# A change to a kernel

A Trainium2 kernel in raw Bass. Each change is traced through the code before it is run; then its result is given, and at the end why.

## The inputs

From the reference program:

~~~python
D_MODEL = 1024
BATCH = 1
SEQ = 512
DEPTH = 1
D_CONV = D_MODEL
CONV_WIDTH = 3
N_HEADS = 16
HEAD_DIM = 64
D_ATTN = N_HEADS * HEAD_DIM
ATTN_PATTERNS = ((128, 1), (512, 4), (2048, 16))
QB = 128
IN_COLS = 4 * D_CONV + 4 * D_ATTN + 2 * D_MODEL
EPS = 1e-6
NEG_INF = -1e30
FORCE_SCORE = 1e9
ROPE_THETA = 500000.0
Q_BLOCK = 128
A_HEADS = 8
A_KV_HEADS = 2
A_HEAD_DIM = 64
A_ROPE_DIM = A_HEAD_DIM // 4
CMP_LEN = 32
CMP_STRIDE = 16
CMP_HIDDEN = 256
SLC_LEN = 64
SLC_TOPK = 16
WINDOW = 512
A_WIDTH = A_HEADS * A_HEAD_DIM
A_KV_WIDTH = A_KV_HEADS * A_HEAD_DIM
B_HEADS = 8
Q_LORA = 256
KV_LORA = 128
B_NOPE = 64
B_ROPE = 32
B_V = 64
B_QK = B_NOPE + B_ROPE
B_WIDTH = B_HEADS * B_V
MIX_WIDTH = A_WIDTH + B_WIDTH
IN_SIZES = (A_WIDTH, A_KV_WIDTH, A_KV_WIDTH, A_KV_WIDTH, A_KV_WIDTH, A_KV_WIDTH, A_KV_WIDTH,
            3 * A_HEADS, Q_LORA, KV_LORA, B_ROPE)
IN_WIDTH = sum(IN_SIZES)
P_HEADS = 8
N_KEYS = 128
N_EXPERTS = N_KEYS * N_KEYS
P_KEY_DIM = 256
P_TOPK = 16
def setup_inputs(seed=0):
    out = dict(first_inputs(seed))
    for name, value in second_inputs(seed + 1).items():
        if name != "x":
            out[name + "_2"] = value
    return out
def setup_inputs(seed=0):
    import zlib
    import numpy as np
    out = dict(_drawn_inputs(seed))
    spreads = {}
    factors = {'norm_g': 3.433,
     'b_merge': 8.0,
     'norm1_gain_2': 3.031,
     'nsa_q_gain_2': 8.0,
     'nsa_kc_gain_2': 8.0,
     'nsa_ks_gain_2': 8.0,
     'nsa_kw_gain_2': 8.0,
     'mla_q_lora_gain_2': 5.789,
     'mla_kv_lora_gain_2': 5.125,
     'mla_q_gain_2': 6.065,
     'mla_k_gain_2': 5.643,
     'out_gain_a_2': 5.417,
     'out_gain_b_2': 5.332,
     'norm2_gain_2': 8.0,
     'peer_w_q_2': 5.375,
     'peer_sub_keys_2': 5.353,
     'peer_u_2': 5.925,
     'peer_v_2': 5.339}
    for name, (base, spread) in spreads.items():
        noise = np.random.default_rng([zlib.crc32(name.encode()), seed]).standard_normal(out[name].shape)
        drawn = base * np.exp(spread * noise) if base else spread * noise
        out[name] = __import__('jax').numpy.asarray(drawn.astype(out[name].dtype))
    for name, factor in factors.items():
        out[name] = (out[name] * factor).astype(out[name].dtype)
    return out
~~~

## The kernel

This version passes the check below. Parts that the changes do not touch are left out, as marked.

~~~python
from contextlib import ExitStack
import concourse.bass as bass
import numpy as np
from concourse import mybir
F32 = mybir.dt.float32
F32R = mybir.dt.float32r
I32 = mybir.dt.int32
U32 = mybir.dt.uint32
ALU = mybir.AluOpType
ACT = mybir.ActivationFunctionType
AX = mybir.AxisListType.X
P = 128
T = 512
TT = T // P
D = 1024
KC = D // P
# ... lines 17 to 19 left out
J_A = 0
J_B = J_A + 64
J_C = J_B + 32
# ... lines 23 to 33 stand in the diff
CMP_LEN = 32
CMP_STRIDE = 16
QOFF = [0, 128, 384, 768]
# ... lines 37 to 43 left out
    parts, at = [], 0
# ... lines 45 to 67 left out
    put("iota", np.tile(np.arange(P), (P, 1)))
# ... lines 69 to 86 left out
CONSTS = _consts()
# ... lines 88 to 98 left out
class Job:
    def __init__(self, m, i=0, per=RING):
        assert per % RING == 0
        self.n = i * per + m
        self.turn = i * (per // RING) + m // RING
        self.slot = m % RING
        self.parts = (m, i, per)
    def ahead(self, by=AHEAD):
# ... lines 107 to 113 stand in the diff
            return ctx.enter_context(nc.semaphore(name))
        KB = 1024
        base = nc.sbuf_base if isinstance(nc.sbuf_base, int) else 0
        base = (base + 63) // 64 * 64
        def at(name, place, shape, dt=F32):
            return nc.alloc_sbuf_tensor_at(name, shape, dt, offset=base + int(place))
        ROW = 2 * KB
        raw = at("raw", 0, [P, RING, D])
        whi = at("whi", 16 * KB, [P, RING, D], F32R)
        wlo = at("wlo", 32 * KB, [P, RING, D], F32R)
        res = at("res", 48 * KB, [P, KC, T])
        act_hi = at("act_hi", 64 * KB, [P, KC, T], F32R)
        act_lo = at("act_lo", 80 * KB, [P, KC, T], F32R)
# ... lines 127 to 159 left out
        R = (place + 31) // 32 * 32
# ... lines 161 to 225 left out
        i16f = at("i16f", R + 82 * KB, [P, 16, 16])
        vals = at("vals", R + 83 * KB, [P, 8, 16])
        vci = at("vci", R + 83.5 * KB, [P, 8, 16], U32)
# ... lines 229 to 243 stand in the diff
            return con[rows, a:b] if cols is None else con[rows, a + cols.start:a + cols.stop]
        def g(name, j=0, rows=slice(0, P)):
            a = GAIN[name] + j
            return gain[rows, a:a + 1]
        ident, ones = k("ident"), k("ones")
        const_landed, x_landed = sem("const_landed"), sem("x_landed")
        raw_landed = [sem(f"raw_landed{i}") for i in range(RING)]
        hi_made = sem("hi_made")
        lo_made = sem("lo_made")
        job_done = sem("job_done")
        taken = [sem(f"taken{i}") for i in range(RING)]
        setup_done, halfb_made = sem("setup_done"), sem("halfb_made")
        sq_made, ssq_made, ms_made, rstd_made = (sem(s) for s in ("sq_made", "ssq_made", "ms_made", "rstd_made"))
        diag_made, row_made, normed, hi_act, lo_act = (sem(s) for s in ("diag_made", "row_made", "normed", "hi_act", "lo_act"))
        v_turned, vtok_copied = sem("v_turned"), sem("vtok_copied")
        bias_landed = [sem("bias_landed0"), sem("bias_landed1")]
        scores_made, scores_masked, negmax_made = sem("scores_made"), sem("scores_masked"), sem("negmax_made")
        probs_exp, inv_made, probs_scaled = sem("probs_exp"), sem("inv_made"), sem("probs_scaled")
        probs_turned, turned_copied, heads_mixed = sem("probs_turned"), sem("turned_copied"), sem("heads_mixed")
        conv_step, zc_tanh, za_tanh = sem("conv_step"), sem("zc_tanh"), sem("za_tanh")
# ... lines 264 to 269 stand in the diff
            if name not in NS:
                NS[name] = sem(name)
            return NS[name]
        def make_hi(act, j):
            act.wait_ge(raw_landed[j.slot], (j.turn + 1) * 16)
            act.wait_ge(job_done, j.n + 1)
            act.activation(whi[:, j.slot, :], raw[:, j.slot, :], ACT.Copy).then_inc(hi_made, 1)
        def make_lo(dve, j):
            dve.wait_ge(hi_made, j.n + 1)
            dve.tensor_tensor(wlo[:, j.slot, :], raw[:, j.slot, :], whi[:, j.slot, :].bitcast(F32),
                              ALU.subtract).then_inc(lo_made, 1)
        def multiply(pe, j, hi, lo, before=None):
            pe.wait_ge(lo_made, j.n + 1 + RING)
            pe.wait_ge(taken[j.slot], j.turn + 1)
            for kc in range(KC):
                w = slice(kc * P, (kc + 1) * P)
                wh, wl = whi[:, j.slot, w], wlo[:, j.slot, w]
                if before:
                    before(kc)
                pe.matmul(bank[j.slot][:, :], wh, hi[:, kc, :], start=(kc == 0), stop=False)
                pe.matmul(bank[j.slot][:, :], wh, lo[:, kc, :], start=False, stop=False)
                last = pe.matmul(bank[j.slot][:, :], wl, hi[:, kc, :], start=False, stop=(kc == KC - 1))
            last.then_inc(job_done, 1)
        def result_of(eng, j):
            eng.wait_ge(job_done, j.n + 1 + RING)
        def was_taken(eng, j):
            eng.wait_ge(taken[j.slot], j.turn + 2)
# ... lines 297 to 367 left out
        def turn_selection(pe, tt):
            pe.wait_ge(S("selected"), tt + 1)
            if tt:
                pe.wait_ge(S("sel_copied"), tt)
            for n in range(3):
                last = pe.transpose(bank[4][:, n * P:(n + 1) * P], sel[:, n, :, :].rearrange("p h k -> p (h k)"), ident)
            last.then_inc(S("sel_turned"), 1)
# ... lines 375 to 387 stand in the diff
            pool.dma_start(gain[:, :], gains).then_inc(const_landed, 16)
            pool.memset(neg_half[:, :], -0.5).then_inc(setup_done, 1)
            pool.memset(prod[:, 0:2], 0.0).then_inc(setup_done, 1)
            pool.wait_ge(setup_done, 2)
            pool.wait_ge(ms_made, 1)
            pool.tensor_tensor(rstd[:, 0:4], ms[:, 0:4], neg_half[:, 0:4], ALU.pow).then_inc(rstd_made, 1)
            with pool.Fori(0, KC) as c:
                for e in range(2):
                    pool.wait_ge(scores_masked, c * 8 + 1)
                    pool.dma_start(bias[:, e, :], alibi[bass.ds(c * 2 + e, 1), :, :]).then_inc(bias_landed[e], 16)
            pool.wait_ge(ms_made, 2)
            pool.tensor_tensor(rstd[:, 0:4], ms[:, 0:4], neg_half[:, 0:4], ALU.pow).then_inc(rstd_made, 1)
            pool.wait_ge(ms_made, 3)
            pool.tensor_tensor(rstd[:, 4:8], ms[:, 4:8], neg_half[:, 0:4], ALU.pow).then_inc(rstd_made, 1)
            def power(n_ms, n, rows=P, view=None):
                pool.wait_ge(ms_made, n_ms)
                view = view or (lambda t: t[0:rows, 0:n])
                pool.tensor_tensor(view(rstd), view(ms), view(neg_half), ALU.pow).then_inc(rstd_made, 1)
            pool.wait_ge(job_done, J_C + RING)
            pool.dma_start(pos_i[:, :], positions.broadcast_to((P, T))).then_inc(S("pos_landed"), 16)
            pool.dma_start(w2s[:, :, :, :], cmp_w2).then_inc(S("w2_landed"), 16)
            pool.wait_ge(job_done, J_D + 1 + RING)
# ... lines 410 to 415 left out
            power(8, 64)
            power(9, 8)
            power(10, 4)
# ... lines 419 to 436 stand in the diff
                for tt in range(TT):
                    for kc in range(n):
                        last = pe.matmul(bank[b][:, col + tt:col + tt + 1], squares[:, kc, tt * P:(tt + 1) * P],
                                         ones[:, 0:1], start=(kc == 0), stop=(kc == n - 1))
                return last
            def row_of(b, slot):
                for tt in range(TT):
                    last = pe.matmul(bank[b][:, tt * P:(tt + 1) * P], ones, diag[:, slot + tt, :],
                                     start=True, stop=True)
                return last
            pe.sem_inc(job_done, RING)
            pe.wait_ge(const_landed, 32)
            pe.wait_ge(sq_made, KC)
            sums_of_squares(4, 0, sq).then_inc(ssq_made, 1)
# ... lines 451 to 514 left out
            sums_of_squares(4, 4, sq2).then_inc(ssq_made, 1)
# ... lines 516 to 594 left out
            pe.matmul(bank[7][0:N_CMP, 96:98], kc_sq[:, :], halves, start=True, stop=True).then_inc(ssq_made, 1)
# ... lines 596 to 654 left out
            sums_of_squares(0, 4, sqo[:, 4:8, :], 4).then_inc(ssq_made, 1)
# ... lines 656 to 660 left out
            for m in range(8):
                multiply(pe, Job(J_E + m), act_hi, act_lo)
            pe.wait_ge(sq_made, 4 * KC)
            sums_of_squares(4, 0, sq).then_inc(ssq_made, 1)
            pe.wait_ge(diag_made, DIAG_O + 12)
            row_of(5, 0).then_inc(row_made, 1)
# ... lines 667 to 672 stand in the diff
                    for half in range(2):
                        last = pe.matmul(bank[7][:, tt * 8 + h:tt * 8 + h + 1],
# ... lines 675 to 716 stand in the diff
            for b in range(RING):
                act.sem_inc(taken[b], 1)
            act.sem_inc(turned_copied, 1)
            act.wait_ge(x_landed, 16)
            for kc in range(KC):
                act.activation(sq[:, kc, :], res[:, kc, :], ACT.Square).then_inc(sq_made, 1)
            for m in range(AHEAD):
                make_hi(act, Job(m))
            for kc in range(KC):
                act.wait_ge(normed, kc + 1)
                act.activation(act_hi[:, kc, :], hg[:, kc, :], ACT.Copy).then_inc(hi_act, 1)
# ... lines 728 to 733 left out
            def copy_turned(c, e):
                act.wait_ge(probs_turned, c * 8 + 4 * e + 2)
                act.activation(probT[:, 0, 0:256], bank[4][:, 0:256], ACT.Copy).then_inc(turned_copied, 1)
                act.activation(probT[:, 1, P:2 * P], bank[4][:, 256:384], ACT.Copy).then_inc(turned_copied, 1)
                for qt in (2, 3):
                    act.wait_ge(probs_turned, c * 8 + 4 * e + qt + 1)
                    act.activation(probT[:, 0:qt + 1, qt * P:(qt + 1) * P],
                                   bank[3 + qt][:, 0:QW[qt]].rearrange("p (k q) -> p k q", q=P),
                                   ACT.Copy).then_inc(turned_copied, 1)
            with act.Fori(0, KC) as c:
# ... lines 744 to 748 left out
                act.activation(qT[:, :], bank[0][:, :], ACT.Copy).then_inc(taken[0], 1)
                make_hi(act, J(2).ahead())
                result_of(act, J(1))
                act.activation(kT[:, :], bank[1][:, :], ACT.Copy).then_inc(taken[1], 1)
                make_hi(act, J(3).ahead())
                result_of(act, J(2))
                act.activation(vT[:, :], bank[2][:, :], ACT.Copy).then_inc(taken[2], 1)
# ... lines 756 to 758 left out
                act.activation(xc[:, :], bank[3][:, :], ACT.Copy).then_inc(taken[3], 1)
                act.wait_ge(v_turned, c + 1)
                act.activation(vtok[:, :, :], bank[7][:, :].rearrange("p (t v) -> p t v", t=TT),
                               ACT.Copy).then_inc(vtok_copied, 1)
# ... lines 763 to 772 left out
                act.activation(yc_hi[:, bass.ds(c, 1), :], conv[:, :], ACT.Copy).then_inc(ychi_made, 1)
# ... lines 774 to 776 left out
                act.activation(ya_hi[:, bass.ds(c, 1), :], sgate[:, :], ACT.Copy).then_inc(yahi_made, 1)
            with act.Fori(0, 4) as i:
                def J(m):
                    return Job(J_B + m, i, 8)
                for h in range(2):
# ... lines 782 to 784 left out
                    act.activation(tg[:, 0, :], bank[0][:, :], ACT.Tanh, scale=0.5,
                                   bias=half_b[:, bass.ds(i * 2 + h, 1)]).then_inc(taken[0], 1)
# ... lines 787 to 789 left out
                    act.activation(tg[:, 1, :], bank[2][:, :], ACT.Tanh, scale=0.5,
                                   bias=half_b[:, bass.ds(i * 2 + h + 8, 1)]).then_inc(taken[2], 1)
# ... lines 792 to 794 left out
            for m in range(8):
                make_hi(act, Job(J_C + m).ahead())
                was_taken(act, Job(J_C + m))
                act.activation(sq[:, m, :], res[:, m, :], ACT.Square).then_inc(sq_made, 1)
                act.wait_ge(hg_made, m + 1)
                act.activation(sq2[:, m, :], hg[:, m, :], ACT.Square).then_inc(sq_made, 1)
            for kc in range(KC):
                act.wait_ge(normed, KC + kc + 1)
                act.activation(act_hi[:, kc, :], hg[:, kc, :], ACT.Copy).then_inc(hi_act, 1)
            def copy(dst, src, sm, scale=1.0):
                act.activation(dst, src, ACT.Copy, scale=scale).then_inc(sm, 1)
# ... lines 806 to 845 left out
            for kv in range(2):
                act.wait_ge(S("hidden_made"), kv + 1)
                act.activation(hid[:, 2 * kv:2 * kv + 2, :], bank[kv][:, 0:4 * N_CMP].rearrange("p (h n) -> p h n", h=2),
                               ACT.Gelu_apprx_tanh).then_inc(S("hid_made"), 1)
# ... lines 850 to 920 left out
            for m in range(8):
                make_hi(act, Job(J_E + m).ahead())
                was_taken(act, Job(J_E + m))
                square(sq[:, m, :], res[:, m, :], sq_made)
            for c in range(8):
                act.wait_ge(normed, 3 * KC + c + 1)
                copy(act_hi[:, c, :], hg[:, c, :], hi_act)
            for m in range(16):
                j = Job(J_F + m)
                make_hi(act, j.ahead())
# ... lines 931 to 982 stand in the diff
        def _(dve):
            dve.sem_inc(lo_made, RING)
            dve.sem_inc(scores_masked, 1)
            dve.sem_inc(ya_made, 1)
            dve.sem_inc(mg_split, 1)
# ... lines 988 to 990 left out
            def make_ms(b, col, to, width, step):
                dve.tensor_scalar(ms[:, to:to + 4], bank[b][:, col:col + 4], 1.0 / width, EPS,
                                  ALU.mult, ALU.add).then_inc(ms_made, 1)
# ... lines 994 to 997 left out
            dve.wait_ge(ssq_made, 1)
# ... lines 999 to 1001 left out
            dve.wait_ge(rstd_made, 1)
# ... lines 1003 to 1007 left out
            for kc in range(KC):
                dve.wait_ge(hi_act, kc + 1)
                dve.tensor_tensor(act_lo[:, kc, :], hg[:, kc, :], act_hi[:, kc, :].bitcast(F32),
                                  ALU.subtract).then_inc(lo_act, 1)
# ... lines 1012 to 1034 left out
            with dve.Fori(0, KC) as c:
# ... lines 1036 to 1048 left out
                dve.tensor_tensor(prod[:, 2:T + 2], bank[0][:, :], xc[:, :], ALU.mult).then_inc(taken[0], 1)
# ... lines 1050 to 1053 left out
                dve.scalar_tensor_tensor(out=conv[:, :], in0=prod[:, 1:T + 1], scalar=tap(1), in1=conv[:, :],
                                         op0=ALU.mult, op1=ALU.add).then_inc(conv_step, 1)
                dve.wait_ge(conv_step, c * 3 + 2)
                dve.scalar_tensor_tensor(out=conv[:, :], in0=prod[:, 0:T], scalar=tap(0), in1=conv[:, :],
                                         op0=ALU.mult, op1=ALU.add).then_inc(conv_step, 1)
# ... lines 1059 to 1061 left out
                dve.tensor_tensor(conv[:, :], conv[:, :], bank[1][:, :], ALU.mult).then_inc(taken[1], 1)
                make_lo(dve, J(7).ahead())
                dve.wait_ge(zc_tanh, c + 1)
                dve.scalar_tensor_tensor(out=sgate[:, :], in0=sgate[:, :], scalar=1.0, in1=bank[2][:, :],
                                         op0=ALU.add, op1=ALU.mult).then_inc(taken[2], 1)
# ... lines 1067 to 1071 left out
                dve.tensor_tensor(yc_lo[:, bass.ds(c, 1), :], conv[:, :],
                                  yc_hi[:, bass.ds(c, 1), :].bitcast(F32), ALU.subtract).then_inc(y_split, 1)
# ... lines 1074 to 1234 left out
            dve.scalar_tensor_tensor(out=kcr[:, :], in0=kcr[:, :], scalar=g("kc"), in1=bank[3][:, 256:256 + N_CMP],
                                     op0=ALU.mult, op1=ALU.mult).then_inc(S("kc_normed"), 1)
# ... lines 1237 to 1337 left out
            dve.wait_ge(ssq_made, 5)
            dve.tensor_scalar(ms[:, 0:8], bank[0][:, 0:8], 1.0 / 512, EPS, ALU.mult, ALU.add).then_inc(ms_made, 1)
            dve.wait_ge(rstd_made, 7)
# ... lines 1341 to 1347 left out
            for c in range(8):
                dve.wait_ge(hi_act, 2 * KC + c + 1)
                dve.tensor_tensor(act_lo[:, c, :], o_a[:, c, :] if c < 4 else o_b[:, c - 4, :],
                                  act_hi[:, c, :].bitcast(F32), ALU.subtract).then_inc(lo_act, 1)
            for m in range(8):
# ... lines 1353 to 1355 left out
                dve.tensor_tensor(res[:, m, :], res[:, m, :], bank[j.slot][:, :], ALU.add).then_inc(taken[j.slot], 1)
            dve.wait_ge(ssq_made, 6)
            make_ms(4, 0, 0, D, 1)
            dve.wait_ge(rstd_made, 8)
            diagonals(0, 0)
            dve.wait_ge(row_made, 21)
            for c in range(KC):
                dve.scalar_tensor_tensor(out=hg[:, c, :], in0=res[:, c, :], scalar=g("norm2", c), in1=bank[5][:, :],
                                         op0=ALU.mult, op1=ALU.mult).then_inc(normed, 1)
            for c in range(KC):
                dve.wait_ge(hi_act, 3 * KC + c + 1)
                dve.tensor_tensor(act_lo[:, c, :], hg[:, c, :], act_hi[:, c, :].bitcast(F32),
# ... lines 1368 to 1373 stand in the diff
            step = S("route_step")
            def then(ins):
                q[0] += 1
                ins.then_inc(step, 1)
                dve.wait_ge(step, q[0])
            def mark(ins):
# ... lines 1380 to 1405 stand in the diff
                then(dve.tensor_tensor(cand[:, :, :, :], vv[:, :, 0, :].unsqueeze(3).broadcast_to((P, 8, 16, 16)),
                                       vv[:, :, 1, :].unsqueeze(2).broadcast_to((P, 8, 16, 16)), ALU.add))
                def flat(t, h):
                    return t[:, h, :, :].rearrange("p a b -> p (a b)")
# ... lines 1410 to 1422 stand in the diff
                    mark(dve.max_index(vci[:, h, 8:16], vals[:, h, 8:16], flat(crep, h)))
                dve.wait_ge(step, q[0])
# ... lines 1425 to 1430 stand in the diff
                                           caf[:, half, :, :].rearrange("p h k -> p (h k)").unsqueeze(2).broadcast_to((P, P, 16)),
                                           ALU.is_equal))
                    ii = i16f[:, :, :].rearrange("p (h a) k -> p h a k", a=2)[:, :, half, :]
                    then(dve.tensor_tensor(eq[:, :, :, :], eq[:, :, :, :],
# ... lines 1435 to 1482 stand in the diff
def lay_out(i):
    f = {k: np.asarray(v) for k, v in i.items()}
    w_in = _weights(f["w_in"][0])
    part = {n: w_in[8 * j:8 * j + 8] for j, n in enumerate("xc bg cg zc q k v za gc ga".split())}
    woc, woa, wo = (_weights(f[n][0]) for n in ("w_out_conv", "w_out_attn", "w_o"))
    a = np.stack([part[n] for n in "q k v xc cg bg zc za".split()], 1).reshape(64, P, D)
    b = np.stack([part["gc"], woc, part["ga"], woa], 1).reshape(32, P, D)
    w2 = f["w_in_2"][0]
    cut = np.cumsum([0, 512, 128, 128, 128, 128, 128, 128, 24, 256, 128, 32])
    q, kc, vc, ks, vs, kw, vw, gt, cq, ckv, kr = (w2[:, cut[j]:cut[j + 1]] for j in range(11))
    order = [h for c in range(4) for h in (c, c + 4)]
    qh = q.reshape(D, 8, 64)[:, order].reshape(D, 512)
    krg = np.zeros((D, P), w2.dtype)
    krg[:, 0:24] = gt
    krg[:, 64:96] = kr
    d = np.concatenate([cq, ckv, krg, kc[:, :64], vc[:, :64], kc[:, 64:], vc[:, 64:], ks, kw, vs, vw, qh], 1)
    wo2 = f["w_out_2"][0]
# ... lines 1500 to 1507 stand in the diff
    def put(name, v):
        gains[:v.shape[0], GAIN[name]:GAIN[name] + v.shape[1]] = v
# ... lines 1510 to 1512 left out
    put("conv_w", f["conv_w"][0].reshape(3, 8, P).transpose(2, 1, 0).reshape(P, 24))
    put("norm1", chunks(f["norm1_gain_2"][0]))
    for n, s in (("q", "nsa_q_gain_2"), ("kc", "nsa_kc_gain_2"), ("ks", "nsa_ks_gain_2"), ("kw", "nsa_kw_gain_2")):
# ... lines 1516 to 1530 left out
    return dict(
        tiles=tiles, x_t=f["x"][0].T.reshape(KC, P, T).transpose(1, 0, 2), consts=CONSTS, gains=gains,
# ... lines 1533 to 1535 left out
        sub_keys=f["peer_sub_keys_2"][0].transpose(3, 0, 1, 2).reshape(P, 16, P),
    )
def kernel(**inputs):
    import concourse.bacc as bacc
    from concourse.bass_utils import run_bass_kernel_spmd
    nc = bacc.Bacc("TRN2", target_bir_lowering=False, num_devices=1)
    arrays = {n: np.ascontiguousarray(a) for n, a in lay_out(inputs).items()}
# ... lines 1543 to 1550 stand in the diff
~~~

## The check

Each version is built for the chip and then run in the instruction-level simulator with its race detector on. The run must end, and the outputs must be finite and agree with the reference within bounds. A version can fail by a data race, a semaphore race, a deadlock, NaN or inf, wrong values, a read of memory that it has not written, or a refusal by the build. The simulator fills memory that was never written with NaN and refuses most reads of bytes that still belong to an earlier tile.

## Change 1, to the kernel above

~~~diff
--- before.py
+++ after.py
@@ -23,11 +23,15 @@
 J_D = J_C + 8
 J_E = J_D + 14
 J_F = J_E + 8
-J_P = J_F + 16
+J_U = J_F + 16
+J_V = J_U + P
 GROUPS = 16
 GJ = 8
-JOBS_G = 2 * GJ
-JOBS = J_P + GROUPS * JOBS_G
+JOBS = J_V + GROUPS * GJ
+U_FIRST = 4
+U_TILE = 11
+U_GATES = U_FIRST + TT * U_TILE
+U_REST = U_GATES + T // 16
 RING = 4
 AHEAD = 2
 N_CMP = 31
@@ -107,7 +111,7 @@
         m, i, per = self.parts
         return Job(m + by, i, per)
 def two_layer_kernel(nc, tiles, x_t, consts, gains, alibi, positions, cmp_w1, cmp_w2, w_uq, w_ukv,
-                     sub_keys, gates_dram, out):
+                     sub_keys, gates_dram, acts_dram, out):
     ctx = ExitStack()
     with ctx:
         def sem(name):
@@ -229,15 +233,15 @@
         ca = at("ca", R + 84 * KB, [P, 2, 8, 16], U32)
         caf = at("caf", R + 85 * KB, [P, 2, 8, 16])
         sel = at("sel", R + 86 * KB, [P, 3, 8, 16])
-        vsum = at("vsum", R + 87.5 * KB, [P, 2, 8])
-        selT = at("selT", R + 88 * KB, [P, 3, T])
-        hot = at("hot", R + 72 * KB, [P, 8, 2, P])
+        selT = at("selT", R + 87.5 * KB, [P, 3, T])
+        vsum = at("vsum", R + 93.5 * KB, [P, 2, 8])
+        hot = at("hot", R + 64 * KB, [P, 16, 2, P])
         stage = at("stage", R, [P, 2, P, 64])
         wg = at("wg", R, [P, 2, TT * 2, GJ, 64])
-        h_hi = at("h_hi", R + 32 * KB, [P, GJ, T], F32R)
-        h_lo = at("h_lo", R + 48 * KB, [P, GJ, T], F32R)
-        gelu = at("gelu", R + 64 * KB, [P, 2, T])
-        hf = at("hf", R + 68 * KB, [P, 2, T])
+        h_hi = at("h_hi", R + 32 * KB, [P, 2, GJ, T], F32R)
+        h_lo = at("h_lo", R + 64 * KB, [P, 2, GJ, T], F32R)
+        hf = at("hf", R + 64 * KB, [P, 2, GJ, T])
+        gelu = at("gelu", R + 93.75 * KB, [P, 4, T])
         bank = [ctx.enter_context(nc.psum_tensor(f"bank{i}", [P, T], F32)) for i in range(8)]
         def k(name, rows=slice(0, P), cols=None):
             a, b = CONST[name]
@@ -264,6 +268,7 @@
         yc_made, ya_made, ychi_made, yahi_made, y_split = (sem(s) for s in ("yc_made", "ya_made", "ychi_made", "yahi_made", "y_split"))
         merged, mghi_made, mg_split = sem("merged"), sem("mghi_made"), sem("mg_split")
         hg_made = sem("hg_made")
+        acts_stored = [sem(f"acts_stored{i}") for i in range(RING)]
         stored = sem("stored")
         NS = {}
         def S(name):
@@ -375,13 +380,24 @@
         block = ctx.enter_context(nc.Block())
         @block.sync
         def _(sp):
-            with sp.Fori(0, JOBS // RING) as i:
-                for s in range(RING):
-                    sp.wait_ge(lo_made, i * RING + s + 1)
-                    sp.dma_start(raw[:, s, :], tiles[i * RING + s, :, :]).then_inc(raw_landed[s], 16)
-            for m in range(JOBS // RING * RING, JOBS):
-                sp.wait_ge(lo_made, m + 1)
-                sp.dma_start(raw[:, m % RING, :], tiles[m, :, :]).then_inc(raw_landed[m % RING], 16)
+            def load(j):
+                sp.wait_ge(lo_made, j.n + 1)
+                sp.dma_start(raw[:, j.slot, :], tiles[j.n, :, :]).then_inc(raw_landed[j.slot], 16)
+            with sp.Fori(0, (J_U + 8) // RING) as i:
+                for m in range(RING):
+                    load(Job(m, i))
+            for m in range((J_U + 8) // RING * RING, J_U + 8):
+                load(Job(m))
+            with sp.Fori(0, P // RING) as i:
+                for m in range(RING):
+                    load(Job(J_U + 8 + m, i))
+                    j = Job(J_U + m, i)
+                    was_taken(sp, j)
+                    sp.dma_start(acts_dram[bass.ds(i * RING + m, 1), :, :], gelu[:, m, :])\
+                        .then_inc(acts_stored[m], 16)
+            with sp.Fori(0, (JOBS - J_V - 8) // RING) as i:
+                for m in range(RING):
+                    load(Job(J_V + 8 + m, i))
         @block.gpsimd
         def _(pool):
             pool.dma_start(con[:, :], consts).then_inc(const_landed, 16)
@@ -419,18 +435,29 @@
             pool.wait_ge(job_done, J_F + 1 + RING)
             pool.dma_start(subk[:, :, :], sub_keys).then_inc(S("subk_landed"), 16)
             power(11, 32)
-            pool.wait_ge(S("gates_stored0"), 16 * 5)
-            pool.wait_ge(S("gates_stored1"), 16 * 5)
             def load_gates(grp, slot):
                 pool.dma_start(wg[:, slot, :, :, :].rearrange("p b j t -> p b (j t)"),
                                gates_dram[:, :, bass.ds(grp * GJ, GJ), :].rearrange("b p j t -> p b (j t)"))\
                     .then_inc(S(f"wg_landed{slot}"), 16)
+            def load_acts(grp, slot):
+                pool.dma_start(hf[:, slot, :, :], acts_dram[bass.ds(grp * GJ, GJ), :, :].rearrange("j p t -> p j t"))\
+                    .then_inc(S(f"hf_landed{slot}"), 16)
+            pool.wait_ge(S("gates_stored0"), 16 * 5)
+            pool.wait_ge(S("gates_stored1"), 16 * 5)
             load_gates(0, 0)
             load_gates(1, 1)
+            for m in range(RING):
+                pool.wait_ge(acts_stored[m], 16 * 2)
+            load_acts(0, 0)
+            for m in range(RING):
+                pool.wait_ge(acts_stored[m], 16 * (P // RING))
+            load_acts(1, 1)
             with pool.Fori(0, GROUPS // 2 - 1) as g2:
                 for slot in range(2):
                     pool.wait_ge(S("gated"), g2 * 16 + 8 * (slot + 1))
                     load_gates(g2 * 2 + (2 + slot), slot)
+                    result_of(pool, Job(J_V + GJ * slot + GJ - 1, g2, 2 * GJ))
+                    load_acts(g2 * 2 + (2 + slot), slot)
         @block.tensor
         def _(pe):
             def sums_of_squares(b, col, squares, n=KC):
@@ -667,6 +694,9 @@
             pe.wait_ge(lo_act, 4 * KC)
             for m in range(16):
                 multiply(pe, Job(J_F + m), act_hi, act_lo)
+            def u_job(n):
+                multiply(pe, Job(J_U + n), act_hi, act_lo)
+            u_job(0)
             was_taken(pe, Job(J_F + 15))
             for h in range(8):
                 for tt in range(TT):
@@ -675,42 +705,54 @@
                                          sqf[:, 2 * h + half, tt * P:(tt + 1) * P], ones[:, 0:1],
                                          start=(half == 0), stop=(half == 1))
             last.then_inc(ssq_made, 1)
-            for m in range(12, 15):
-                was_taken(pe, Job(J_F + m))
-            pe.wait_ge(S("subk_landed"), 16)
-            for tt in range(TT):
-                if tt:
-                    pe.wait_ge(S("routes_scaled"), 8 * tt)
+            u_job(1)
+            def routes(tt):
                 for hc in range(16):
-                    last = pe.matmul(bank[hc // 4][:, (hc % 4) * P:(hc % 4 + 1) * P],
+                    last = pe.matmul(bank[4 + hc // 4][:, (hc % 4) * P:(hc % 4 + 1) * P],
                                      pq[:, hc, tt * P:(tt + 1) * P], subk[:, hc, :], start=True, stop=True)
                 last.then_inc(S("routes_made"), 1)
-                if tt:
-                    turn_selection(pe, tt - 1)
+            pe.wait_ge(S("subk_landed"), 16)
+            pe.wait_ge(ms_made, 11)
+            routes(0)
+            u_job(2)
+            u_job(3)
+            for tt in range(TT):
+                for m in range(U_TILE):
+                    u_job(U_FIRST + U_TILE * tt + m)
+                    if m == 2:
+                        pe.wait_ge(S("routes_scaled"), 8 * tt + 8)
+                        if tt:
+                            turn_selection(pe, tt - 1)
+                    if m == 4 and tt + 1 < TT:
+                        if tt:
+                            pe.wait_ge(S("sel_copied"), tt)
+                        routes(tt + 1)
             turn_selection(pe, TT - 1)
-            pe.wait_ge(S("routes_scaled"), 8 * TT)
-            pe.sem_inc(S("gates_made4"), 2)
+            pe.wait_ge(S("sel_copied"), TT)
+            pe.sem_inc(S("gates_made4"), 4)
             with pe.Fori(0, TT) as tile:
-                for buf in range(2):
-                    with pe.Fori(0, 4) as quarter:
-                        for grp in range(4):
-                            gi = tile * 32 + quarter * 4 + (buf * 16 + grp)
-                            pe.wait_ge(S("hot_made"), gi + 1)
-                            pe.wait_ge(S("gates_copied"), gi + 1)
-                            for x in range(4):
-                                slot = (grp % 2) * 4 + x
-                                last = pe.matmul(bank[grp][:, x * P:(x + 1) * P], hot[:, slot, 0, :],
-                                                 hot[:, slot, 1, :], start=True, stop=True)
-                            last.then_inc(S("gates_made4"), 1)
-            pe.wait_ge(S("gates_copied"), 128 + 4)
-            def group(grp):
-                for jj in range(GJ):
-                    multiply(pe, Job(J_P + jj, grp, JOBS_G), act_hi, act_lo)
-                for dc in range(KC):
-                    multiply(pe, Job(J_P + GJ + dc, grp, JOBS_G), h_hi, h_lo,
-                             lambda kc: dc == 0 and pe.wait_ge(S("h_split"), grp * GJ + kc + 1))
-            with pe.Fori(0, GROUPS) as grp:
-                group(grp)
+                for q in range(8):
+                    multiply(pe, Job(J_U + U_GATES + q, tile, 8), act_hi, act_lo)
+                    for grp in range(4):
+                        gi = tile * 32 + (q * 4 + grp)
+                        pe.wait_ge(S("hot_made"), gi + 1)
+                        pe.wait_ge(S("gates_copied"), gi + 1)
+                        for x in range(4):
+                            slot = grp * 4 + x
+                            last = pe.matmul(bank[4 + grp][:, x * P:(x + 1) * P], hot[:, slot, 0, :],
+                                             hot[:, slot, 1, :], start=True, stop=True)
+                        last.then_inc(S("gates_made4"), 1)
+            with pe.Fori(0, (P - U_REST) // RING) as i:
+                for m in range(RING):
+                    multiply(pe, Job(J_U + U_REST + m, i), act_hi, act_lo)
+            with pe.Fori(0, GROUPS // 2) as g2:
+                for slot in range(2):
+                    for dc in range(KC):
+                        def part_split(kc):
+                            if dc == 0:
+                                pe.wait_ge(S("h_split"), g2 * 16 + (8 * slot + kc + 1))
+                        multiply(pe, Job(J_V + GJ * slot + dc, g2, 2 * GJ), h_hi[:, slot, :, :],
+                                 h_lo[:, slot, :, :], part_split)
         @block.scalar
         def _(act):
             act.dma_start(res[:, :, :], x_t).then_inc(x_landed, 16)
@@ -931,52 +973,93 @@
                 result_of(act, j)
                 copy(pq[:, m, :], bank[j.slot][:, :], S("pq_copied"))
                 square(sqf[:, m, :], bank[j.slot][:, :], taken[j.slot])
-            act.wait_ge(rstd_made, 9)
-            for tt in range(TT):
+            def activation_of(j, turn):
+                act.wait_ge(acts_stored[(j.slot - J_U) % RING], turn * 16 + 16)
+                result_of(act, j)
+                act.activation(gelu[:, (j.slot - J_U) % RING, :], bank[j.slot][:, :],
+                               ACT.Gelu_apprx_tanh).then_inc(taken[j.slot], 1)
+            def u_job(n):
+                j = Job(J_U + n)
+                make_hi(act, j.ahead())
+                activation_of(j, n // RING)
+            def scale_routes(tt):
                 act.wait_ge(S("routes_made"), tt + 1)
                 if tt:
                     act.wait_ge(S("ssb_used"), tt)
                 for h in range(8):
                     act.activation(ssb[:, 2 * h:2 * h + 2, :],
-                                   bank[h // 2][:, (h % 2) * 256:(h % 2) * 256 + 256].rearrange("p (a n) -> p a n", a=2),
+                                   bank[4 + h // 2][:, (h % 2) * 256:(h % 2) * 256 + 256].rearrange("p (a n) -> p a n", a=2),
                                    ACT.Copy, scale=rstd[:, tt * 8 + h:tt * 8 + h + 1]).then_inc(S("routes_scaled"), 1)
-                act.wait_ge(S("vals_shifted"), tt + 1)
-                act.activation(sel[:, 2, :, :], sel[:, 2, :, :], ACT.Exp).then_inc(S("vals_exp"), 1)
+            def copy_selection(tt):
                 act.wait_ge(S("sel_turned"), tt + 1)
                 copy(selT[:, :, tt * P:(tt + 1) * P], bank[4][:, 0:3 * P].rearrange("p (n t) -> p n t", n=3),
                      S("sel_copied"))
+            for slot in range(RING):
+                act.sem_inc(acts_stored[slot], 16)
+            act.wait_ge(ssq_made, 7)
+            u_job(0)
+            u_job(1)
+            act.wait_ge(rstd_made, 9)
+            scale_routes(0)
+            u_job(2)
+            u_job(3)
+            for tt in range(TT):
+                for m in range(U_TILE):
+                    u_job(U_FIRST + U_TILE * tt + m)
+                    if m == 3 and tt:
+                        copy_selection(tt - 1)
+                    if m == 7 and tt + 1 < TT:
+                        scale_routes(tt + 1)
+                    if m == 8:
+                        act.wait_ge(S("vals_shifted"), tt + 1)
+                        act.activation(sel[:, 2, :, :], sel[:, 2, :, :], ACT.Exp).then_inc(S("vals_exp"), 1)
+            copy_selection(TT - 1)
             act.sem_inc(S("gates_copied"), 4)
             act.sem_inc(S("gates_stored0"), 16)
             act.sem_inc(S("gates_stored1"), 16)
             with act.Fori(0, TT) as tile:
-                for buf in range(2):
-                    act.wait_ge(S(f"gates_stored{buf}"), tile * 16 + 16)
-                    with act.Fori(0, 4) as quarter:
-                        for grp in range(4):
-                            gi = tile * 32 + quarter * 4 + (buf * 16 + grp)
-                            act.wait_ge(S("gates_made4"), gi + 3)
-                            act.activation(stage[:, buf, :, bass.ds(quarter * 16 + grp * 4, 4)].rearrange("p j t -> p t j"),
-                                           bank[grp][:, :].rearrange("p (t j) -> p t j", t=4),
-                                           ACT.Copy).then_inc(S("gates_copied"), 1)
-                    act.wait_ge(S("gates_copied"), tile * 32 + 16 * (buf + 1) + 4)
-                    act.dma_start(gates_dram[bass.ds(tile * 2 + buf, 1), :, :, :],
-                                  stage[:, buf, :, :]).then_inc(S(f"gates_stored{buf}"), 16)
-            def group(grp, last=False):
-                for m in range(JOBS_G):
-                    j = Job(J_P + m, grp, JOBS_G)
-                    if not (last and m + AHEAD >= JOBS_G):
+                for q in range(8):
+                    j = Job(J_U + U_GATES + q, tile, 8)
+                    make_hi(act, j.ahead())
+                    activation_of(j, tile * 2 + (U_GATES + q) // RING)
+                    buf = q // 4
+                    if q % 4 == 0:
+                        act.wait_ge(S(f"gates_stored{buf}"), tile * 16 + 16)
+                    for grp in range(4):
+                        gi = tile * 32 + (q * 4 + grp)
+                        act.wait_ge(S("gates_made4"), gi + 5)
+                        t = (q % 4) * 16 + grp * 4
+                        act.activation(stage[:, buf, :, t:t + 4].rearrange("p j t -> p t j"),
+                                       bank[4 + grp][:, :].rearrange("p (t j) -> p t j", t=4),
+                                       ACT.Copy).then_inc(S("gates_copied"), 1)
+                    if q % 4 == 3:
+                        act.wait_ge(S("gates_copied"), tile * 32 + (4 * q + 8))
+                        act.dma_start(gates_dram[bass.ds(tile * 2 + buf, 1), :, :, :],
+                                      stage[:, buf, :, :]).then_inc(S(f"gates_stored{buf}"), 16)
+            with act.Fori(0, (P - U_REST) // RING) as i:
+                for m in range(RING):
+                    j = Job(J_U + U_REST + m, i)
+                    make_hi(act, j.ahead())
+                    activation_of(j, i + (U_REST + m) // RING)
+            def weigh_hi(grp, slot, m):
+                act.wait_ge(S("gated"), grp * GJ + (m + 1))
+                act.activation(h_hi[:, slot, m, :], hf[:, slot, m, :], ACT.Copy).then_inc(S("h_hi_made"), 1)
+            for m in range(GJ):
+                weigh_hi(0, 0, m)
+            def group(g2, slot, last=False):
+                for dc in range(KC):
+                    j = Job(J_V + GJ * slot + dc, g2, 2 * GJ)
+                    if not (last and dc + AHEAD >= KC):
                         make_hi(act, j.ahead())
-                    if m < GJ:
-                        result_of(act, j)
-                        act.activation(gelu[:, m % 2, :], bank[j.slot][:, :], ACT.Gelu_apprx_tanh)\
-                            .then_inc(taken[j.slot], 1)
-                        act.wait_ge(S("gated"), grp * GJ + m + 1)
-                        act.activation(h_hi[:, m, :], hf[:, m % 2, :], ACT.Copy).then_inc(S("h_hi_made"), 1)
-            with act.Fori(0, GROUPS - 1) as grp:
-                group(grp)
-            group(GROUPS - 1, last=True)
-            for j in (12, 13, 14, 15):
-                was_taken(act, Job(J_P + j, GROUPS - 1, JOBS_G))
+                    if not last:
+                        weigh_hi(g2 * 2 + (slot + 1), 1 - slot, dc)
+            with act.Fori(0, GROUPS // 2 - 1) as g2:
+                group(g2, 0)
+                group(g2, 1)
+            group(GROUPS // 2 - 1, 0)
+            group(GROUPS // 2 - 1, 1, last=True)
+            for slot in range(RING):
+                was_taken(act, Job(JOBS - RING + slot))
             act.dma_start(out, res[:, :, :]).then_inc(stored, 16)
             act.wait_ge(stored, 16)
         @block.vector
@@ -1368,6 +1451,9 @@
                                   ALU.subtract).then_inc(lo_act, 1)
             for m in range(16):
                 make_lo(dve, Job(J_F + m).ahead())
+            def u_job(n):
+                make_lo(dve, Job(J_U + n).ahead())
+            u_job(0)
             dve.wait_ge(ssq_made, 7)
             dve.tensor_scalar(ms[:, 0:32], bank[7][:, 0:32], 1.0 / 256, EPS, ALU.mult, ALU.add).then_inc(ms_made, 1)
             q = [0]
@@ -1380,26 +1466,34 @@
                 q[0] += 1
                 ins.then_inc(step, 1)
             iota = k("iota")
+            for n in range(1, U_FIRST):
+                u_job(n)
             for tt in range(TT):
-                if tt:
-                    dve.wait_ge(S("sel_turned"), tt)
+                def beside(m):
+                    u_job(U_FIRST + U_TILE * tt + m)
                 for hc in range(16):
                     if hc % 2 == 0:
                         dve.wait_ge(S("routes_scaled"), 8 * tt + hc // 2 + 1)
                     mark(dve.max(v16[:, hc, 0:8], ssb[:, hc, :]))
+                beside(0)
                 dve.wait_ge(step, q[0])
                 for hc in range(16):
                     mark(dve.match_replace(srep[:, hc, :], v16[:, hc, 0:8], ssb[:, hc, :], LOWEST))
                     mark(dve.max_index(i16[:, hc, 0:8], v16[:, hc, 0:8], ssb[:, hc, :]))
+                    if hc == 7:
+                        beside(1)
+                beside(2)
                 dve.wait_ge(step, q[0])
                 for hc in range(16):
                     mark(dve.max(v16[:, hc, 8:16], srep[:, hc, :]))
+                beside(3)
                 dve.wait_ge(step, q[0])
                 for hc in range(16):
                     ins = dve.max_index(i16[:, hc, 8:16], v16[:, hc, 8:16], srep[:, hc, :])
                     if hc < 15:
                         mark(ins)
                 ins.then_inc(S("ssb_used"), 1)
+                beside(4)
                 dve.wait_ge(S("ssb_used"), tt + 1)
                 mark(dve.tensor_copy(i16f[:, :, :], i16[:, :, :]))
                 vv = v16[:, :, :].rearrange("p (h a) k -> p h a k", a=2)
@@ -1410,13 +1504,17 @@
                 for h in range(8):
                     mark(dve.max(vals[:, h, 0:8], flat(cand, h)))
                 dve.wait_ge(step, q[0])
+                beside(5)
                 for h in range(8):
                     mark(dve.match_replace(flat(crep, h), vals[:, h, 0:8], flat(cand, h), LOWEST))
                     mark(dve.max_index(vci[:, h, 0:8], vals[:, h, 0:8], flat(cand, h)))
                 dve.wait_ge(step, q[0])
                 for h in range(8):
                     mark(dve.max(vals[:, h, 8:16], flat(crep, h)))
+                beside(6)
                 dve.wait_ge(step, q[0])
+                if tt:
+                    dve.wait_ge(S("sel_turned"), tt)
                 dve.tensor_tensor(sel[:, 2, :, :], vals[:, :, :], vals[:, :, 0:1].broadcast_to((P, 8, 16)), ALU.subtract)\
                     .then_inc(S("vals_shifted"), 1)
                 for h in range(8):
@@ -1425,6 +1523,7 @@
                 mark(dve.tensor_scalar(ca[:, 0, :, :], vci[:, :, :], 4, None, ALU.logical_shift_right))
                 then(dve.tensor_scalar(ca[:, 1, :, :], vci[:, :, :], 15, None, ALU.bitwise_and))
                 then(dve.tensor_copy(caf[:, :, :, :], ca[:, :, :, :]))
+                beside(7)
                 for half in range(2):
                     then(dve.tensor_tensor(eq[:, :, :, :].rearrange("p h k a -> p (h k) a"),
                                            iota[:, 0:16].unsqueeze(1).broadcast_to((P, P, 16)),
@@ -1435,48 +1534,66 @@
                                            ii.unsqueeze(2).broadcast_to((P, 8, 16, 16)), ALU.mult))
                     then(dve.tensor_reduce(sel[:, half, :, :].rearrange("p h k -> p (h k)"),
                                            eq[:, :, :, :].rearrange("p h k a -> p (h k) a"), AX, ALU.add))
+                    beside(8 + half)
                 dve.wait_ge(S("vals_exp"), tt + 1)
                 then(dve.tensor_reduce(vsum[:, 0, :], sel[:, 2, :, :], AX, ALU.add))
                 then(dve.reciprocal(vsum[:, 1, :], vsum[:, 0, :]))
                 dve.tensor_tensor(sel[:, 2, :, :], sel[:, 2, :, :], vsum[:, 1, :].unsqueeze(2).broadcast_to((P, 8, 16)),
                                   ALU.mult).then_inc(S("selected"), 1)
+                beside(10)
             dve.wait_ge(S("sel_copied"), TT)
             with dve.Fori(0, TT) as tile:
-                for buf in range(2):
-                    with dve.Fori(0, 4) as quarter:
-                        for grp in range(4):
-                            gi = tile * 32 + quarter * 4 + (buf * 16 + grp)
-                            dve.wait_ge(S("gates_made4"), gi + 1)
-                            for x in range(4):
-                                t = tile * P + quarter * 16 + (buf * 64 + grp * 4 + x)
-                                slot = (grp % 2) * 4 + x
-                                dve.tensor_scalar(hot[:, slot, 0, :], iota, selT[:, 0, bass.ds(t, 1)], None, ALU.is_equal)
-                                ins = dve.tensor_scalar(hot[:, slot, 1, :], iota, selT[:, 1, bass.ds(t, 1)],
-                                                        selT[:, 2, bass.ds(t, 1)], ALU.is_equal, ALU.mult)
-                            ins.then_inc(S("hot_made"), 1)
-            def group(grp, slot, lap, last=False):
+                for q in range(8):
+                    make_lo(dve, Job(J_U + U_GATES + q, tile, 8).ahead())
+                    for grp in range(4):
+                        dve.wait_ge(S("gates_made4"), tile * 32 + (q * 4 + grp + 1))
+                        for x in range(4):
+                            t = tile * P + (q * 16 + grp * 4 + x)
+                            slot = grp * 4 + x
+                            dve.tensor_scalar(hot[:, slot, 0, :], iota, selT[:, 0, bass.ds(t, 1)], None, ALU.is_equal)
+                            ins = dve.tensor_scalar(hot[:, slot, 1, :], iota, selT[:, 1, bass.ds(t, 1)],
+                                                    selT[:, 2, bass.ds(t, 1)], ALU.is_equal, ALU.mult)
+                        ins.then_inc(S("hot_made"), 1)
+            with dve.Fori(0, (P - U_REST) // RING) as i:
+                for m in range(RING):
+                    make_lo(dve, Job(J_U + U_REST + m, i).ahead())
+            def weigh(grp, slot, m):
+                dve.tensor_tensor(hf[:, slot, m, :].rearrange("p (b t) -> p b t", t=64),
+                                  hf[:, slot, m, :].rearrange("p (b t) -> p b t", t=64),
+                                  wg[:, slot, :, m, :], ALU.mult).then_inc(S("gated"), 1)
+            def weigh_lo(grp, slot, m):
+                dve.wait_ge(S("h_hi_made"), grp * GJ + (m + 1))
+                dve.tensor_tensor(h_lo[:, slot, m, :], hf[:, slot, m, :], h_hi[:, slot, m, :].bitcast(F32),
+                                  ALU.subtract).then_inc(S("h_split"), 1)
+            def group_landed(lap, slot):
                 dve.wait_ge(S(f"wg_landed{slot}"), lap * 16 + 16)
-                for m in range(JOBS_G):
-                    j = Job(J_P + m, grp, JOBS_G)
-                    if not (last and m + AHEAD >= JOBS_G):
+                dve.wait_ge(S(f"hf_landed{slot}"), lap * 16 + 16)
+            group_landed(0, 0)
+            for m in range(GJ):
+                weigh(0, 0, m)
+            for m in range(GJ):
+                weigh_lo(0, 0, m)
+            def group(g2, slot, last=False):
+                if not last:
+                    group_landed(g2 + slot, 1 - slot)
+                for dc in range(KC):
+                    j = Job(J_V + GJ * slot + dc, g2, 2 * GJ)
+                    if not (last and dc + AHEAD >= KC):
                         make_lo(dve, j.ahead())
-                    if m < GJ:
-                        was_taken(dve, j)
-                        dve.tensor_tensor(hf[:, m % 2, :].rearrange("p (b t) -> p b t", t=64),
-                                          gelu[:, m % 2, :].rearrange("p (b t) -> p b t", t=64),
-                                          wg[:, slot, :, m, :], ALU.mult).then_inc(S("gated"), 1)
-                        dve.wait_ge(S("h_hi_made"), grp * GJ + m + 1)
-                        dve.tensor_tensor(h_lo[:, m, :], hf[:, m % 2, :], h_hi[:, m, :].bitcast(F32),
-                                          ALU.subtract).then_inc(S("h_split"), 1)
-                    else:
-                        result_of(dve, j)
-                        dve.tensor_tensor(res[:, m - GJ, :], res[:, m - GJ, :], bank[j.slot][:, :], ALU.add)\
-                            .then_inc(taken[j.slot], 1)
+                    if not last:
+                        weigh(g2 * 2 + (slot + 1), 1 - slot, dc)
+                        if dc:
+                            weigh_lo(g2 * 2 + (slot + 1), 1 - slot, dc - 1)
+                    result_of(dve, j)
+                    dve.tensor_tensor(res[:, dc, :], res[:, dc, :], bank[j.slot][:, :], ALU.add)\
+                        .then_inc(taken[j.slot], 1)
+                if not last:
+                    weigh_lo(g2 * 2 + (slot + 1), 1 - slot, KC - 1)
             with dve.Fori(0, GROUPS // 2 - 1) as g2:
-                group(g2 * 2, 0, g2)
-                group(g2 * 2 + 1, 1, g2)
-            group(GROUPS - 2, 0, GROUPS // 2 - 1)
-            group(GROUPS - 1, 1, GROUPS // 2 - 1, last=True)
+                group(g2, 0)
+                group(g2, 1)
+            group(GROUPS // 2 - 1, 0)
+            group(GROUPS // 2 - 1, 1, last=True)
 def _weights(a):
     n = a.shape[1] // P
     return a.reshape(KC, P, n, P).transpose(2, 1, 0, 3).reshape(n, P, KC * P)
@@ -1500,8 +1617,8 @@
     wo2 = np.concatenate([wo2[:512].reshape(8, 64, D)[order].reshape(512, D), wo2[512:]], 0)
     u = f["peer_u_2"][0].reshape(P, GROUPS, GJ, KC, P).transpose(1, 2, 4, 3, 0).reshape(GROUPS, GJ, P, D)
     v = f["peer_v_2"][0].reshape(P, GROUPS, GJ, KC, P).transpose(1, 3, 0, 2, 4).reshape(GROUPS, KC, P, D)
-    peer = np.concatenate([u, v], 1).reshape(GROUPS * JOBS_G, P, D)
-    tiles = np.concatenate([a, b, wo, _weights(d), _weights(wo2), _weights(f["peer_w_q_2"][0]), peer], 0)
+    u, v = u.reshape(P, P, D), v.reshape(GROUPS * KC, P, D)
+    tiles = np.concatenate([a, b, wo, _weights(d), _weights(wo2), _weights(f["peer_w_q_2"][0]), u, v], 0)
     def chunks(v):
         return v.reshape(-1, P).T
     gains = np.zeros((P, N_GAIN), np.float32)
@@ -1543,8 +1660,9 @@
     args = [nc.dram_tensor(n, a.shape, mybir.dt.from_np(a.dtype), kind="ExternalInput").ap()
             for n, a in arrays.items()]
     gates = nc.dram_tensor("gates_dram", (TT * 2, P, P, 64), F32, kind="Internal").ap()
+    acts = nc.dram_tensor("acts_dram", (P, P, T), F32, kind="Internal").ap()
     out = nc.dram_tensor("out_t", (P, KC, T), F32, kind="ExternalOutput").ap()
-    two_layer_kernel(nc, *args, gates, out)
+    two_layer_kernel(nc, *args, gates, acts, out)
     r = run_bass_kernel_spmd(nc, [arrays], core_ids=[0])
     out = r.results[0]["out_t"]
     return np.ascontiguousarray(out.transpose(2, 1, 0).reshape(1, T, D))
~~~

### Trace

1. Hunks, in order.
 - Constants: the PEER jobs split into J_U and J_V. With J_C=96, J_D=104, J_E=118 and J_F=126, J_U=142, J_V=270 and JOBS=398; U_GATES=48, U_REST=80.
 - Signature: `acts_dram` added.
 - SBUF: `selT`, `vsum`, `hot`, `h_hi`, `h_lo`, `hf`, `gelu` moved or grown.
 - Semaphores: `acts_stored[0..3]`.
 - SP: loads, and stores of `gelu` to `acts_dram`.
 - Pool: `load_acts` into `hf`, `hf_landed0/1`.
 - PE: U jobs on banks 0-3, routes and gates moved to banks 4-7, V jobs in groups.
 - ACT: GELU into 4 slots, scaling, gate copies, `weigh_hi`.
 - DVE: `make_lo` calls interleaved, hot tiles, weighing in place.
 - Host: tile order, the DRAM tensor.

2. SBUF bytes relative to R.
 - `hot` is 16*2*128*4 = 16 KB, 64..80.
 - `hf` and `h_lo` are 2*8*512*4 = 32 KB, both 64..96.
 - `h_hi` is 32..64 and `wg` 0..32.
 - `selT` is 87.5..93.5 and `vsum` sits at 93.5.
 - `gelu` is 4*2 KB, 93.75..101.75.

 So `hf[:, 1]`, at 80..96, covers all but the last 0.25 KB of `gelu[:, 0]` (93.75..95.75) and the first 0.25 KB of `gelu[:, 1]`. What else lies near 101.75 is in left-out lines, so no total is formed.

3. `h_lo` on top of `hf`: is it safe? `weigh_lo` reads `hf[:, slot, m]` and writes the same bytes elementwise after `h_hi_made`, so ACT's read of `hf` has ended. The next `load_acts` into that slot waits `result_of(pool, Job(J_V + GJ * slot + GJ - 1, g2, 2 * GJ))`, after PE's reads. Closed.

4. Job indexing. J_U%4 = 2, so n=0 uses bank 2, and `(j.slot - J_U) % RING` = 0 = n%4. In the tile loop, turn is `tile * 2 + (48+q)//4`: n=48 gives 12, n=79 gives 6+13 = 19. In the rest loop, n=80 gives 20 and n=127 gives 11+20 = 31. SP loads 0..149, then 150..277, then 278..397: all 398 once.

5. Does the start of U deadlock? The F loop makes lows through job 145. PE `u_job(0)` is job 142, which is available. DVE's `u_job(0)` needs ACT's high part for job 146, made after `act.wait_ge(ssq_made, 7)`. PE gives that after `u_job(0)` and `was_taken(pe, Job(J_F + 15))`, which needs nothing later. SP's load of job 150 waits for the low part of 146, then its store waits for the activation of 142. Closed.

6. Routing trips. Tile 0: PE runs U jobs 4..6 and waits `routes_scaled` 8, which ACT gave before its `u_job(2)`. At m=4 `routes(1)` writes banks 4-7, all scaled by then. For tt=1, `turn_selection(0)` at m=2 uses bank 4 after `routes_scaled` 16; ACT copies it at m=3, and `routes(2)` waits `sel_copied` 1. DVE signals `vals_shifted` after `beside(6)`; ACT's m=8 job needs its low part from `beside(4)`, so ACT reaches the Exp. `beside(8)` and `beside(9)` stand before DVE's `vals_exp` wait, but their highs need only ACT's jobs, whose waits are already met. No cycle.

7. Does the bank 7 sum collide with `routes(0)`? `pe.wait_ge(ms_made, 11)` follows DVE's read of `bank[7][:, 0:32]`. Closed.

8. Gates. `gates_made4` starts at 4. DVE waits gi+1, so gi=4 needs gate 0 finished before hot slots 0..3 are reused. ACT waits gi+5, gate gi itself. PE waits `gates_copied` gi+1 with a start of 4, so each bank was copied out four gates before. The store at q=3 of tile 0 waits 20 = 16+4, and at q=7 36 = 32+4. Closed.

9. `acts_stored` counts. ACT runs `act.sem_inc(acts_stored[slot], 16)` once per slot. Each slot then receives 32 stores of 16, so it ends at 16*33 = 528. ACT's own wait `turn * 16 + 16` counts the seed: turn 1 needs 32, the seed and store 0. Its last, turn 31, needs 512, the seed and 31 stores.

10. Pool's first wait is `16 * 2`, the seed plus one store per slot, that is activations 0..3, while `load_acts(0, 0)` reads 0..7. Is that unordered? Pool has already waited `gates_stored` 80. ACT issued those last stores after n=79, having waited for store turn 18 in every slot. Activations 0..75 are therefore in DRAM. `hf[:, 0]` at 64..80 also lies clear of `gelu`, and the `hot` reads ended before the gate copies. Closed by the gates wait.

11. Pool's second wait is `16 * (P // RING)` = 512. With the seed it is met after 31 stores per slot: in slot 0 by the store of n=120, in slot 3 by n=123. `load_acts(1, 1)` then writes `hf[:, 1]` at 80..96. Are the last users of `gelu[:, 0]` and `gelu[:, 1]` finished?
 - ACT's activation of n=124 writes `gelu[:, 0]` after `acts_stored[0]` reaches 512, the very value Pool waits for. Neither waits on the other.
 - The n=124 store reads `gelu[:, 0]`, and n=125 does likewise in slot 1. Their increments, 512 to 528, are waited on by nobody.

 Pool's other earlier waits, the gates and `wg` issue, stop at n=79. So DMA writes into R+93.75..R+96 are unordered with ACT's write and with the stores' reads. The Trainium skill's DMA page says nothing orders DMAs across the engines and that the ordering an author has is the completion semaphore; the full count here would be 528.

12. Does timing hide it? Pool issues the 2 MB load once n=123's store has landed, while PE is still on or near job n=124, whose activation follows. The missing order holds on every schedule, whichever finishes first. Values may be spoiled too: activation 124 can overwrite loaded data of group 1, or the load can replace it before it is stored.

13. The same short count leaves a DRAM question. Group 15 is loaded at g2=6, slot 1 and reads `acts_dram` 120..127; no wait names the stores of 124..127. This comes much later than step 11.

14. V groups, briefly. `group_landed(g2 + slot, 1 - slot)`: g2=0, slot 0 waits lap 0 of slot 1, then slot 1 waits lap 1 of slot 0. `h_split` g2*16+8*slot+kc+1 matches the order made. Pool's `gated` wait of 8 or 16 precedes reuse of `wg`. No hang.

15. Ranking. The unordered SBUF accesses of step 11 are met first and on every schedule; step 13 leaves only a later question. No deadlock or illegal operand was found in the printed lines. The forecast is a data race between the second `load_acts` and the last turn of `gelu`.

Verdict before the run: it fails with a data race (chance of passing: 6 in 100).

### Result

The version failed with a data race.

~~~text
RaceCondition: Single-core race (core 0)
WRITE(hf_155) without proper synchronization with prior op WRITE(gelu_156) which is Activation instruction #1217, but this WRITE is only synchronized with Activation instructions through #1216. The current op is SDMA packets on SWDGE queue 0 (qPoolDynamic) engines 0,1,2,3,4,5,6,7,8,9,10,11,12,13,14,15 (#27 on engine 0).
Prior Instruction I-7732 : ACT Activation wait:S[job_done]>=R[Activation_tmp_7729] out=[dt.float32@gelu_156_set+512:[[2048, 128], [1, 512]]] in=[dt.float32@bank3_set:[[512, 128], [1, 512]], 0, 1, 0] func=ActivationFunctionType.Gelu_apprx_tanh  update:S[taken3]++1
Current Instruction I-400 :  PL DMACopy wait:S[acts_stored3]>=512 out=[dt.float32@hf_155_set+4096:[[8192, 128], [512, 8], [1, 512]]] in=[dt.float32@acts_dram_set+524288:[[512, 128], [65536, 8], [1, 512]]] queue=qPoolDynamic mode=Copy oob_is_err=True cce_op=AluOpType.bypass single_packet=False ant_dge_precooked=False  update:S[hf_landed1]+=16
~~~

## Trying a fix

Step 11 found it: `hf_155_set+4096` is `hf[:, 1]`; `gelu_156_set+512` with `bank3` is slot 1, activation 125. Pool's 512 omits the seed. The patch waits 528, corrects the first count likewise, and issues SP's stores before loads needing lows that DVE makes later.

~~~diff
--- before.py
+++ after.py
@@ -391,9 +391,10 @@
             with sp.Fori(0, P // RING) as i:
                 for m in range(RING):
-                    load(Job(J_U + 8 + m, i))
                     j = Job(J_U + m, i)
                     was_taken(sp, j)
                     sp.dma_start(acts_dram[bass.ds(i * RING + m, 1), :, :], gelu[:, m, :])\
                         .then_inc(acts_stored[m], 16)
+                for m in range(RING):
+                    load(Job(J_U + 8 + m, i))
             with sp.Fori(0, (JOBS - J_V - 8) // RING) as i:
                 for m in range(RING):
@@ -448,8 +449,8 @@
             load_gates(1, 1)
             for m in range(RING):
-                pool.wait_ge(acts_stored[m], 16 * 2)
+                pool.wait_ge(acts_stored[m], 16 * 3)
             load_acts(0, 0)
             for m in range(RING):
-                pool.wait_ge(acts_stored[m], 16 * (P // RING))
+                pool.wait_ge(acts_stored[m], 16 * (P // RING + 1))
             load_acts(1, 1)
             with pool.Fori(0, GROUPS // 2 - 1) as g2:
~~~

Count 528 orders the load after stores 124..127, closing step 13 too. Alone it would deadlock: load 276 needs low 272, which DVE makes after `hf_landed1`, while store 126 stands behind that load. Storing four first breaks this. Loads already reach U index 4i+7, while activation 4i+3 needs the high of 4i+5. Later groups trace clean; hidden overlaps in left-out lines remain the main risk. Chance of passing: 80 in 100.

The patched version passed the check.

The pass shows the race gone; it does not test either half alone, and the patched version was not run on a chip. The patch cures. `16 * 3` is not needed, since the gates wait covers activations 0..7, and the raised count on slots 2 and 3 is not needed for the overlap; it bears only on the doubt of step 13. With 528 on slots 0 and 1 alone, the reordering would not be needed either: stores 124 and 125 stand ahead of load 276, and loads 274 and 275 need only lows 270 and 271, which DVE makes before it waits for `hf_landed1`. That variant was not run. SP's loads give up their place between the stores. The deadlock of 528 on all four slots without the reordering follows from the code, unrun.

## Why change 1 failed

The rule comes from code and message: conflicting accesses by ACT and a DMA on another engine's queue, or by two DMAs on different queues, need a semaphore path. The seed `act.sem_inc(acts_stored[slot], 16)` and 31 stores reach 512; the last store makes 528.

Before the change `gelu` (R+64..68 KB) and `hf` (R+68..72 KB) were disjoint, and `hf` was written by DVE, not by a DMA. A chip is exposed too: the Trainium skill's DMA page leaves completion semaphores as the ordering, and none covers this; chip damage is not run.

The trace in hindsight. Step 11 decided it: seed plus 31 stores meets 512.

False words:
- Step 2, "all but the last 0.25 KB of `gelu[:, 0]`": `hf[:, 1]` covers all of it.
- Step 5, "lows through job 145" and "high part for job 146": with `AHEAD = 2`, 143 and 144.
- Step 6, "its low part from `beside(4)`": `beside(6)`.
- Step 10, "those last stores after n=79": only the last store on `gates_stored1` is issued after n=79; the last on `gates_stored0` follows n=75. The conclusion stands.
- Step 11, of activation 124, "Neither waits on the other": SP issues store 123 after loading job 273, which waits for the low of job 269, whose high ACT makes after activation 124. So activation 124 is ordered before Pool's load; only its store's read stays open. ACT's open write is 125's, at R+95.75..96 KB, not all of R+93.75..R+96.
- Step 12, "PE is still on or near job n=124" and "activation 124 can overwrite loaded data": activation 124 is already done; 125 is the open write.

Step 13's DRAM doubt was not run on its own; the patched version waits 528 on all four slots, so lacks it.

To carry over. When a semaphore is seeded and a buffer is laid over another, check that the wait before reuse counts the seed plus every last use that no other path orders: 33 increments of 16 here on slots 0 and 1, not 32. Trace the prefetch distance from its printed constant to see which late writes are ordered anyway. Before raising a count, check that what it waits for is not queued behind work that needs the waiter.
